# A change to a kernel

A Trainium2 kernel in raw Bass. Each change is traced through the code before it is run; then its result is given, and at the end why.

## The inputs

From the reference program:

~~~python
D_MODEL = 1024
BATCH = 1
SEQ = 512
DEPTH = 1
GRID_W = 64
CTX_LEN = 256
HY_WIDTH = 512
ML_HEADS = 4
ML_DK = 64
ML_DV = 128
ML_WIDTH = ML_HEADS * ML_DV
MIX_WIDTH = HY_WIDTH + ML_WIDTH
HY_COLS = 3 * HY_WIDTH
QK_COLS = ML_HEADS * ML_DK
N_GATES = 4 * ML_HEADS
ML_COLS = 2 * QK_COLS + 2 * ML_WIDTH + N_GATES
IN_COLS = HY_COLS + ML_COLS
SHORT_W = 3
FILTER_EMB = 33
FILTER_HIDDEN = 64
DECAY_TARGET = 1e-2
FAST_DECAY_PCT = 0.3
SLOW_DECAY_PCT = 1.5
CHUNK = 128
GATE_CAP = 15.0
N_EXPERTS = 16
EXPERT_FF = 2048
CAP_FACTOR = 2
EPS = 1e-6
kernel_name = 'hyena_mlstm_ec_moe_diffusion_block'
_drawn_inputs = setup_inputs
def setup_inputs(seed: int = 0) -> dict:
    key = jax.random.key(seed)
    ks = iter(jax.random.split(key, 40))
    def nrm(shape, scale):
        return scale * jax.random.normal(next(ks), shape, jnp.float32)
    D, E, F, H = D_MODEL, N_EXPERTS, EXPERT_FF, ML_HEADS
    f_bias = jnp.linspace(3.0, 6.0, H, dtype=jnp.float32)[None, :]
    ml_gate_b = jnp.concatenate([nrm((DEPTH, H), 0.1), f_bias + nrm((DEPTH, H), 0.1),
                                 nrm((DEPTH, H), 0.1), f_bias + nrm((DEPTH, H), 0.1)], axis=-1)
    return {
        'x': nrm((BATCH, SEQ, D), 1.0),
        'c': nrm((BATCH, D), 1.0),
        'ctx': nrm((BATCH, CTX_LEN, D), 1.0),
        'c_ctx': nrm((D,), 1.0),
        'w_mod': nrm((DEPTH, D, 6 * D), D ** -0.5),
        'b_mod': nrm((DEPTH, 6 * D), 0.01),
        'pre_norm1': 1.0 + nrm((DEPTH, D), 0.05),
        'post_norm1': 1.0 + nrm((DEPTH, D), 0.05),
        'pre_norm2': 1.0 + nrm((DEPTH, D), 0.05),
        'post_norm2': 1.0 + nrm((DEPTH, D), 0.05),
        'w_in': nrm((DEPTH, D, IN_COLS), D ** -0.5),
        'conv_w': nrm((DEPTH, SHORT_W, HY_COLS), SHORT_W ** -0.5),
        'conv_b': nrm((DEPTH, HY_COLS), 0.01),
        'filt_w1': nrm((DEPTH, FILTER_EMB, FILTER_HIDDEN), FILTER_EMB ** -0.5),
        'filt_b1': nrm((DEPTH, FILTER_HIDDEN), 0.1),
        'filt_w2': nrm((DEPTH, FILTER_HIDDEN, FILTER_HIDDEN), FILTER_HIDDEN ** -0.5),
        'filt_b2': nrm((DEPTH, FILTER_HIDDEN), 0.1),
        'filt_w3': nrm((DEPTH, FILTER_HIDDEN, FILTER_HIDDEN), FILTER_HIDDEN ** -0.5),
        'filt_b3': nrm((DEPTH, FILTER_HIDDEN), 0.1),
        'filt_w4': nrm((DEPTH, FILTER_HIDDEN, 2 * HY_WIDTH), 0.02),
        'filt_freq': 1.0 + nrm((DEPTH, FILTER_HIDDEN), 0.05),
        'hyena_bias': nrm((DEPTH, HY_WIDTH), 0.5),
        'ml_gate_b': ml_gate_b,
        'ml_norm': 1.0 + nrm((DEPTH, ML_WIDTH), 0.05),
        'w_out': nrm((DEPTH, MIX_WIDTH, D), MIX_WIDTH ** -0.5),
        'w_router': nrm((DEPTH, D, E), D ** -0.5),
        'w_exp_gate': nrm((DEPTH, E, D, F), D ** -0.5),
        'w_exp_up': nrm((DEPTH, E, D, F), D ** -0.5),
        'w_exp_down': nrm((DEPTH, E, F, D), F ** -0.5),
    }
def setup_inputs(seed=0):
    import zlib
    import numpy as np
    out = dict(_drawn_inputs(seed))
    spreads = {}
    factors = {'post_norm2': 2.71}
    for name, (base, spread) in spreads.items():
        noise = np.random.default_rng([zlib.crc32(name.encode()), seed]).standard_normal(out[name].shape)
        drawn = base * np.exp(spread * noise) if base else spread * noise
        out[name] = jnp.asarray(drawn.astype(out[name].dtype))
    for name, factor in factors.items():
        out[name] = (out[name] * factor).astype(out[name].dtype)
    return out
~~~

## The kernel

This version passes the check below. Parts that the changes do not touch are left out, as marked.

~~~python
import math
from contextlib import ExitStack
import numpy as np
import concourse.bass as bass
from concourse import mybir
F32 = mybir.dt.float32
ALU = mybir.AluOpType
ACT = mybir.ActivationFunctionType
AX = mybir.AxisListType
D, L, LC = 1024, 512, 256
P = 128
KD = D // P
NLT, NCT = L // P, LC // P
NTT = NLT + NCT
HY, DK, DV, NH = 512, 64, 128, 4
QK = NH * DK
GRID_W = 64
E, FF, CAP = 16, 2048, 64
# ... lines 19 to 23 left out
NSLOT, SLOTF = 8, 4096
CH = 512
# ... lines 26 to 30 left out
R_C, R_CC, R_PRE1, R_PRE2, R_BMOD = 0, 8, 16, 24, 32
R1_ROWS = 80
R_CW, R_CB, R_MLN, R_FB, R_FQ = 0, 36, 48, 52, 55
# ... lines 34 to 40 stand in the diff
    cst[:, C_ID:C_ID + P] = np.eye(P)
    cst[:, C_UP:C_UP + P] = i[:, None] <= i[None, :]
    cst[:, C_LO:C_LO + P] = i[:, None] >= i[None, :]
    cst[:, C_ONE:C_ONE + P] = 1.0
    cst[:, C_BF:C_BF + P] = np.where(i[:, None] <= i[None, :], 0.0, BIG)
# ... lines 46 to 51 stand in the diff
    quarter = D // 4
    omega = 1.0 / (10000.0 ** (np.arange(quarter, dtype=np.float64) / quarter))
    def emb(n):
        ang = np.arange(n, dtype=np.float64)[:, None] * omega[None, :]
        return np.concatenate([np.sin(ang), np.cos(ang)], axis=-1)
# ... lines 57 to 77 left out
    return {"cst": cst, "pos": pe, "zft": zft, "dl": dl, "dft": tiles(fwd), "idft": tiles(inv)}
# ... lines 79 to 84 left out
def block_kernel(nc, A, out):
    ctx = ExitStack()
    with ctx:
        def sb(name, cols, rows=P):
            return ctx.enter_context(nc.sbuf_tensor(name, [rows, cols], F32))
        def sem(name):
            return ctx.enter_context(nc.semaphore(name))
# ... lines 92 to 96 left out
        moe = sb("moe", 6144)
        fr = sb("fr", 3584)
        g2p = sb("g2p", D)
        cst = sb("cst_sb", C_COLS)
        col = sb("col", 620)
        ident = cst[:, C_ID:C_ID + P]
        ones = cst[:, C_ONE:C_ONE + P]
        x3 = xl[:, :].rearrange("p (c n) -> p c n", c=NLT)
# ... lines 105 to 111 left out
        epsc = col[:, 202:203]
# ... lines 113 to 115 left out
        ss2 = col[:, 332:336]
        sd2 = col[:, 336:340]
# ... lines 118 to 124 left out
        sy = col[:, 576:580]
        sdy = col[:, 580:584]
        ry = col[:, 584:588]
# ... lines 128 to 189 left out
        ssq = fr[:, 2580:2596]
        mrow = fr[:, 3072:3584]
        gt = moe[:, 3584:4352]
        xst = moe[:, 0:1024].rearrange("p (k n) -> p k n", k=KD)
# ... lines 194 to 206 stand in the diff
        wra = slot(2, 2304, 2560).rearrange("p (k e) -> p k e", k=KD)
        lgp = slot(2, 0, 512)
        junk = moe[:, 0:1024]
        x1t = yacc[:, :].rearrange("p (k t) -> p k t", k=KD)
        lg = fr[:, 512:576].rearrange("p (c e) -> p c e", c=NLT)
        mx4 = fr[:, 576:580]
# ... lines 213 to 220 left out
        thr = fr[:, 1728:1729]
# ... lines 222 to 228 left out
        shs = fr[:, 3200:3216]
        d_vec1, d_vec2, d_cst, d_filt = map(sem, ["d_vec1", "d_vec2", "d_cst", "d_filt"])
        d_taps, d_dft, d_inv, d_fw = map(sem, ["d_taps", "d_dft", "d_inv", "d_fw"])
        d_x, d_pos, d_ctx, d_row, d_gate, d_wr = map(sem, ["d_x", "d_pos", "d_ctx", "d_row", "d_gate", "d_wr"])
# ... lines 233 to 251 stand in the diff
        TILES = []
        for e2 in range(2):
            for q in range(4):
# ... lines 255 to 263 stand in the diff
        LOADS = [("m", 0, 0), ("m", 1, 1), ("m", 2, 0), ("m", 3, 1), ("i", 0, 0), ("i", 1, 1), ("i", 2, 0),
                 ("i", 3, 1), ("i", 4, 0), ("i", 5, 1), ("o", 0, 0), ("o", 1, 1)]
# ... lines 266 to 293 left out
        def _(sp):
# ... lines 295 to 309 left out
            def weight(n):
                kind, i, at = LOADS[n]
# ... lines 312 to 323 left out
                sp.dma_start(dst, src.rearrange("(k p) n -> p k n", p=P)).then_inc(d_w[at], 16)
            ROWS_BEHIND = {("i", 0): (0, 1), ("i", 1): (2, 3, 4, 5, 6, 7), ("i", 2): (8, 9, 10, 11, 12),
                           ("i", 3): (13, 14), ("i", 4): (15,)}
            def row_part(h):
                if h == 2:
                    sp.wait_ge(S["p_htl"], KD)
                if h >= 3:
                    sp.wait_ge(S["v_mod"], h - 2)
# ... lines 332 to 339 stand in the diff
                dst, loaded = slot(SLOT_OF[r]), d_ring[r]
                if first and i in OWN_HOME:
                    dst, loaded = OWN_HOME[i], d_home[list(OWN_HOME).index(i)]
                ex = 2 * pair + e2
                if kind == "d":
                    src = A["w_exp_down"][0, bass.ds(ex, 1), q * CH:(q + 1) * CH, :]
                    src = src.rearrange("o (p k) n -> p (o k) n", p=P)
                    dst = dst.rearrange("p (k n) -> p k n", k=4)
                else:
                    w = A["w_exp_gate" if kind == "g" else "w_exp_up"]
                    src = w[0, bass.ds(ex, 1), q * 2 * P:(q + 1) * 2 * P, :]
# ... lines 351 to 358 stand in the diff
                    sp.wait_ge(S["p_gu"], 16 * pair + 2 * st + (1 if kind == "g" else 2))
            for n in range(len(LOADS)):
                if n == 2:
                    sp.dma_start(cx, A["ctx"][0].rearrange("(c p) n -> p c n", p=P)).then_inc(d_ctx, 16)
                    sp.dma_start(x3, A["x"][0].rearrange("(c p) n -> p c n", p=P)).then_inc(d_x, 16)
# ... lines 364 to 398 left out
            for i in range(7, NTI - 1):
# ... lines 400 to 402 left out
                else:
                    expert_tile(i + NSLOT - (NTI - 1), 1)
            with sp.Fori(1, NPAIR - 1) as j:
                for i in range(NTI):
# ... lines 407 to 422 stand in the diff
            g.memset(vr2, 0.0).then_inc(S["g_ms"], 1)
            g.memset(brow, 0.0).then_inc(S["g_zero"], 1)
            g.memset(prow, 0.0).then_inc(S["g_zero"], 1)
            g.memset(moe[:, 5632:5888], 0.0).then_inc(S["g_zero"], 1)
            g.memset(epsc, EPS).then_inc(S["g_zero"], 1)
# ... lines 428 to 451 left out
            def combination(j, first):
# ... lines 453 to 459 left out
                for e2 in range(2):
                    af = afp[:, 4 * e2:4 * e2 + 4].rearrange("p (c o) -> p c o", o=1).to_broadcast([P, NLT, CAP])
                    g.tensor_tensor(pw[:, :, CAP * e2:CAP * e2 + CAP], peq[:, :, CAP * e2:CAP * e2 + CAP], af,
                                    ALU.mult).then_inc(S["g_sel"], 1)
            pool.wait_ge(S["v_slot"], 2)
            combination(0, True)
            pool.wait_ge(S["p_dn"], 8)
# ... lines 467 to 472 stand in the diff
            idn = ident
            users = {}
# ... lines 475 to 477 left out
            def upper(m):
                return ident[0:m, 0:m]
# ... lines 480 to 512 left out
            def weights(kind, i):
                n = [t[0:2] for t in LOADS].index((kind, i))
                at = LOADS[n][2]
# ... lines 516 to 729 left out
            def states(n0, n1):
                for n in range(n0, n1):
                    st, d = divmod(n, 2)
# ... lines 733 to 790 left out
            def numerators(n):
# ... lines 792 to 795 left out
                for i, h in enumerate(heads):
                    po = DK * (h % 2)
                    own = slice((h // 2) * (DV + 1), (h // 2 + 1) * (DV + 1))
# ... lines 799 to 870 left out
            def partial_logits(c):
                first = "v_h2" if c < NLT - 1 else "a_h2"
# ... lines 873 to 905 left out
            pe.wait_ge(S["v_wra"], 2)
# ... lines 907 to 909 left out
            mm(B[5][:, 0:E], ones, shs, start=True, stop=True).then_inc(S["p_g1"], 1)
            rows_turned(3)
            partial_logits(3)
# ... lines 913 to 919 stand in the diff
                x = tr(B[6 + c // 2][0:E, (c % 2) * P:(c % 2 + 1) * P], aft[:, c, :], idn)
                if c % 2:
                    x.then_inc(S["p_aft"], 1)
            gate_rows(1, 2, 0)
# ... lines 924 to 930 stand in the diff
            mm(ranks, cst[:, C_UP:C_UP + P], mke[:, :, 1:NSQ], start=True, stop=False)
            pe.wait_ge(S["v_mkt"], 2)
            before = sums.rearrange("p (e n) -> p e n", n=NSQ)[:, :, 0:NSQ - 1]
            mm(ranks, ones, before, start=False, stop=True).then_inc(S["p_rk"], 1)
            keep_busy(2, 1)
            pe.wait_ge(S["v_slot"], 2)
# ... lines 937 to 943 left out
            def gather_quarter(q, ks=(0, 1)):
                for k in ks:
                    for c in range(NLT):
                        if q == 0 and k == 0:
                            pe.wait_ge(S["v_slot"], 3 + c)
                        x = mm(B[FIRST_BANK[q]][:, k * P:(k + 1) * P], x3[:, c, pair_rows(2 * q + k)], psel[:, c, :],
                               start=(c == 0), stop=(c == NLT - 1))
                if ks[-1] == 1:
# ... lines 952 to 958 stand in the diff
                        return OWN_HOME[i]
                    n, r = divmod(ring_turn(i, first), NSLOT)
                    count = NTI // NSLOT * jm + NTI // NSLOT + n + 1
                    pe.wait_ge(d_ring[r], 16 * count)
                    return slot(SLOT_OF[r])
                def weights_turned():
                    pe.wait_ge(S["g_sel"], 2 * jm + 4)
                    for c in range(NLT):
                        x = tr(B[4][:, c * P:(c + 1) * P], pw[:, c, :], idn)
                    x.then_inc(S["p_pwt"], 1)
# ... lines 969 to 978 stand in the diff
                                gather_quarter(0)
                                gather_quarter(1, (0,))
                            elif q < 3:
                                gather_quarter(q + 1)
                            pe.wait_ge(S["a_xs" if q % 2 else "v_xs"], 2 * (q // 2) + 2)
                        if e2 == 0 and q == 0 and not first:
                            pe.wait_ge(S["v_xs"], 4 * jm + 8)
                        if e2 == 0 and q == 2 and not first:
                            pe.wait_ge(S["a_xs"], 4 * jm + 8)
# ... lines 988 to 995 stand in the diff
                                           start=(q == 0 and k == 0), stop=(q == 3 and k == 1))
                            x.then_inc(S["p_gu"], 1)
                        products(wg, 0)
# ... lines 999 to 1004 stand in the diff
                    for k in range(4):
                        x = tr(B[b][:, k * P:(k + 1) * P], hid[:, m, k:CH:4], idn)
# ... lines 1007 to 1043 stand in the diff
                else:
                    scatter(jm, range(0, 6))
# ... lines 1046 to 1058 stand in the diff
                    pe.wait_ge(S["v_yacc"], 8 * jm + 8)
                gather_half(jm, 1)
                pe.wait_ge(S["a_pwt"], jm + 2)
                turn(1, 0)
# ... lines 1063 to 1071 stand in the diff
                    if n == 0:
                        pe.wait_ge(S["a_pwt"], jm + 1)
                        pe.wait_ge(S["a_ye"], 4 * jm + 4)
                    if n >= 2:
                        pe.wait_ge(S["v_yacc"], 8 * jm + n - 1)
                    mm(B[6 + half][:, :], pwt[:, c, :], ye[:, half * CH:(half + 1) * CH],
                       start=True, stop=True).then_inc(S["p_sca"], 1)
            expert_pair(-1, True, False)
# ... lines 1080 to 1094 stand in the diff
            act.dma_start(zft[0:FEMB, :], A["zft"]).then_inc(d_filt, 16)
            act.dma_start(fw1[0:FEMB, :], A["filt_w1"][0]).then_inc(d_filt, 16)
            act.wait_ge(S["g_ms"], 1)
            for n, name in enumerate(("filt_b1", "filt_b2", "filt_b3", "filt_freq")):
                act.dma_start(vr2[R_FB + n:R_FB + n + 1, :].rearrange("p (h n) -> p h n", h=2),
                              A[name].unsqueeze(1).broadcast_to([1, 2, FH])).then_inc(d_vec2, 16)
# ... lines 1101 to 1103 left out
            def link(ins):
                done[0] += 1
                ins.then_inc(S["a_ch"], 1)
                act.wait_ge(S["a_ch"], done[0])
# ... lines 1108 to 1141 left out
            for k in range(KD):
                act.wait_ge(S["p_htl"], k + 1)
                a.activation(ht[:, k, LC:], B[htl_bank[k]][:, :], ACT.Identity, scale=aff1[:, 0, 0, k:k + 1],
                             bias=aff1[:, 0, 1, k:k + 1]).then_inc(S["a_htl"], 1)
# ... lines 1146 to 1182 left out
            def carried(n):
# ... lines 1184 to 1187 left out
                for d in range(2):
                    o = d * (DV + 1)
                    r = 32 * d + 4 * step_of(d, NCT + c) + h
                    a.activation(tot[:, h % 2, c, d, :], B[5 + 2 * (n % 2)][:, o:o + DV + 1], ACT.Copy,
                                 scale=ew[:, 0, r:r + 1]).then_inc(S["a_n2"], 1)
            def head_squares(h):
# ... lines 1194 to 1196 left out
                for c in range(NLT):
                    a.activation(usq[:, c, :], hsum[:, c, h * DV:(h + 1) * DV], ACT.Square,
                                 accum_out=ssq[:, NH * c + h:NH * c + h + 1]).then_inc(S["a_hq"], 1)
# ... lines 1200 to 1228 left out
            for c in range(NLT):
                act.wait_ge(S["p_ytr"], c + 1)
                for h in range(NH):
                    x = a.activation(ymt[:, h, c * P:(c + 1) * P], B[6 + c % 2][:, h * P:(h + 1) * P], ACT.Copy,
                                     scale=v2t[:, R_MLN + h:R_MLN + h + 1])
# ... lines 1234 to 1241 left out
            for c in range(NLT):
                for half in range(2):
# ... lines 1244 to 1247 left out
                    a.activation(junk[:, 0:CH], B[2 * c + half][:, :], ACT.Square,
                                 accum_out=(sy if half else sst)[:, c:c + 1]).then_inc(S["a_sy"], 1)
# ... lines 1250 to 1261 left out
                a.activation(sd2[:, c:c + 1], ss2[:, c:c + 1], ACT.Sqrt, scale=1.0 / D, bias=epsc).then_inc(S["a_ss2"], 1)
                if 1 <= c < 3:
                    x1_half(c - 1, 1)
                if c == 2:
# ... lines 1266 to 1272 stand in the diff
            for h in range(2):
                act.wait_ge(S["p_g1"], h + 4)
                a.activation(g2p[:, h * CH:(h + 1) * CH], B[h][:, :], ACT.Copy).then_inc(S["s_cp"], 1)
            def gathered(j):
                act.wait_ge(S["p_xs"], 2 * j + 3)
                for k in range(4):
                    a.activation(xst[:, 4 + k, :], B[7][:, k * P:(k + 1) * P], ACT.Identity,
                                 scale=aff2[:, 0, 4 + k:5 + k], bias=aff2[:, 1, 4 + k:5 + k]).then_inc(S["a_xs"], 1)
            def expert_pair(j, last):
                def silu(e2):
                    act.wait_ge(S["p_gu"], 16 * j + 8 * e2 + 7)
                    for m in range(2):
                        a.activation(sil[:, m, :], B[m][:, :], ACT.Silu).then_inc(S["a_sil"], 1)
                def weights_turned():
                    act.wait_ge(S["p_pwt"], j + 1)
# ... lines 1288 to 1307 stand in the diff
                weights_turned()
                gathered(j + 1)
                results(1)
            for q in (1, 3):
                act.wait_ge(S["p_xs"], q + 1)
                for k in range(2):
                    dk = 2 * q + k
                    a.activation(xst[:, dk, :], B[FIRST_BANK[q]][:, k * P:(k + 1) * P], ACT.Identity,
                                 scale=aff2[:, 0, dk:dk + 1], bias=aff2[:, 1, dk:dk + 1]).then_inc(S["a_xs"], 1)
# ... lines 1317 to 1333 stand in the diff
            done = [0]
            def link(ins):
                done[0] += 1
                ins.then_inc(S["v_ch"], 1)
                dve.wait_ge(S["v_ch"], done[0])
            def stt(out_, in0, sc, in1, op0, op1):
                return v.scalar_tensor_tensor(out=out_, in0=in0, scalar=sc, in1=in1, op0=op0, op1=op1)
# ... lines 1341 to 1474 left out
            for d in range(2):
                o = d * NTT * 16
                src = B[1][:, o:o + NTT * 16].rearrange("p (s n) -> p s n", s=NTT)[:, :, 8 * d:8 * d + 8]
                bias = gb[:, 8 * d:8 * d + 8].unsqueeze(1).broadcast_to([P, NTT, 8])
# ... lines 1479 to 1551 left out
                    v.tensor_copy(g1p[:, h * CH:(h + 1) * CH], B[h][:, :]).then_inc(S["s_cp"], 1)
            gate_row(0)
            def states(n0, n1):
                for n in range(n0, n1):
                    st, d = divmod(n, 2)
# ... lines 1557 to 1696 left out
            for c in range(NLT):
# ... lines 1698 to 1719 left out
                    v.tensor_reduce(shs, shp.rearrange("p k e -> p e k"), AX.X, ALU.add).then_inc(S["v_wra"], 1)
# ... lines 1721 to 1725 left out
                    x1_half(c - 1, 0)
                if c == 2:
# ... lines 1728 to 1739 stand in the diff
            link(v.tensor_copy(wkb[0:E, :], B[6][0:E, 0:2 * P]))
            dve.wait_ge(S["a_aft"], 1)
            for r in range(CAP // 8):
# ... lines 1743 to 1745 left out
                if r < CAP // 8 - 1:
                    link(v.match_replace(out=nxt[0:halves, :], in_to_replace=top8, in_values=cur[0:halves, :], imm_value=-1.0))
# ... lines 1748 to 1761 stand in the diff
            dve.wait_ge(S["v_slot"], 2)
            def selection(j):
                v.tensor_copy(slp, slotm[:, bass.ds(2 * j, 2), :].rearrange("p e c -> p (e c)")).then_inc(S["v_sel"], 1)
# ... lines 1765 to 1775 left out
            def gathered(j):
                dve.wait_ge(S["p_xs"], 2 * j + 4)
                for k in range(4):
                    v.tensor_scalar(xst[:, k, :], B[6][:, k * P:(k + 1) * P], aff2[:, 0, k:k + 1], aff2[:, 1, k:k + 1],
                                    ALU.mult, ALU.add).then_inc(S["v_xs"], 1)
            def scattered(jm, n):
                c, half = divmod(n, 2)
# ... lines 1783 to 1797 stand in the diff
                hidden(0, 1)
                if not first:
                    for n in range(1, 2 * NLT):
                        scattered(jm, n)
# ... lines 1802 to 1807 stand in the diff
                turned_hidden(1)
                if not last:
                    gathered(jm + 2)
# ... lines 1811 to 1815 left out
            for q in (0, 2):
                if q == 2:
                    selection(0)
                dve.wait_ge(S["p_xs"], q + 1)
                for k in range(2):
                    dk = 2 * q + k
                    v.tensor_scalar(xst[:, dk, :], B[FIRST_BANK[q]][:, k * P:(k + 1) * P], aff2[:, 0, dk:dk + 1],
                                    aff2[:, 1, dk:dk + 1], ALU.mult, ALU.add).then_inc(S["v_xs"], 1)
            expert_pair(-1, True, False)
# ... lines 1825 to 1850 stand in the diff
         "w_exp_down"]
def kernel(**inputs):
# ... lines 1853 to 1863 left out
~~~

## The check

Each version is built for the chip and then run in the instruction-level simulator with its race detector on. The run must end, and the outputs must be finite and agree with the reference within bounds. A version can fail by a data race, a semaphore race, a deadlock, NaN or inf, wrong values, a read of memory that it has not written, or a refusal by the build. The simulator fills memory that was never written with NaN and refuses most reads of bytes that still belong to an earlier tile. The race detector takes semaphore waits and drains, with what follows from them, as order. Queue order serves between TensorE's matmuls and transposes, except in the row-tile case below; on another engine it does not order a compute instruction's write after an earlier compute instruction's read, whatever the distance. It also counts as data races, when nothing orders them, two engines on one PSUM bank and 32-partition quadrant, reads included; two matmuls from different row tiles of one tiling mode into one bank and quadrant; and two Pool instructions in which different Q7 cores both read or both write the same 16 partitions, the cores being counted from each operand's start partition. A wait on an engine's compute instruction covers its earlier compute instructions. Most reads of SBUF or PSUM bytes last written under another tensor's name are refused, padding included.

## Change 1, to the kernel above

~~~diff
--- before.py
+++ after.py
@@ -34,7 +34,8 @@
 R2_ROWS = 56
 C_ID, C_UP, C_LO, C_ONE, C_BF, C_BB, C_IO, C_TC = 0, 128, 256, 384, 512, 640, 768, 832
 C_SUM = 836
-C_COLS = 852
+C_TOK, C_HALF = 852, 856
+C_COLS = 857
 def shape_constants():
     i = np.arange(P)
     cst = np.zeros((P, C_COLS), np.float32)
@@ -46,6 +47,8 @@
     cst[:, C_BB:C_BB + P] = np.where(i[:, None] >= i[None, :], 0.0, BIG)
     cst[:, C_IO:C_IO + CAP] = np.arange(1, CAP + 1)[None, :]
     cst[:, C_SUM:C_SUM + E] = i[:, None] % 32 == np.arange(E)[None, :]
+    cst[:, C_TOK:C_TOK + NLT] = 2 * (i[:, None] + P * np.arange(NLT)[None, :])
+    cst[:, C_HALF] = i >= CAP
     tpos = np.linspace(0.0, 1.0, L, dtype=np.float32)
     by_residue = np.concatenate([np.arange(r, L, 4) for r in RESIDUES])
     cst[:, C_TC:C_TC + NLT] = -tpos[by_residue].reshape(NLT, P).T
@@ -194,13 +197,19 @@
         sil = moe[:, 1024:2048].rearrange("p (b n) -> p b n", b=2)
         hid = moe[:, 2048:3072].rearrange("p (b n) -> p b n", b=2)
         hdt = moe[:, 3072:4096].rearrange("p (b n) -> p b n", b=2)
-        hdl = moe[:, 0:1024].rearrange("p (b n) -> p b n", b=2)
         ye = moe[:, 4096:5120]
         psel = moe[:, 5120:5632].rearrange("p (c n) -> p c n", c=NLT)
         pw = fr[:, 2048:2560].rearrange("p (c n) -> p c n", c=NLT)
         pwt = moe[:, 5632:6144].rearrange("p (c n) -> p c n", c=NLT)
         peq = fr[:, 0:512].rearrange("p (c n) -> p c n", c=NLT)
         y3 = yacc[:, :].rearrange("p (c n) -> p c n", c=NLT)
+        rowid = ctx.enter_context(nc.sbuf_tensor("rowid", [P, 1], mybir.dt.uint32))
+        g2c = fr[:, 512:1024]
+        x1c = fr[:, 1024:1536]
+        rowy = fr[:, 1536:2048]
+        pairsum = fr[:, 3072:3200]
+        wlast = fr[:, 3200:3201]
+        ssl, sdl, rsl = fr[:, 3201:3202], fr[:, 3202:3203], fr[:, 3203:3204]
         OWN_HOME = {6: moe[:, 1024:5120], 23: yacc[:, :]}
         B = [ctx.enter_context(nc.psum_tensor(f"B{i}", [P, 512], F32)) for i in range(8)]
         wr = slot(2, 2048, 2176).rearrange("p (k e) -> p k e", k=KD)
@@ -233,19 +242,22 @@
         d_home = [sem(f"d_home{i}") for i in range(3)]
         d_w = [sem(f"d_w{i}") for i in range(2)]
         d_ring = [sem(f"d_ring{i}") for i in range(NSLOT)]
-        d_out = sem("d_out")
+        d_out, d_rows = map(sem, ["d_out", "d_rows"])
+        X1_ROWS, SLOT_ROWS, Y_ROWS, FOLDED = 1, 2, 3, 4
+        G2_HALVES, X1_COPIED, ROW_NUMBERS, SLOT_WEIGHTS, GATED, LAST_ROWS = 2, 3, 4, 5, 5, 10
+        ALL_ROOTS, LAST_SQUARES, LAST_ROOT = 5, 6, 7
         names = ["p_vt", "p_fil", "p_kf", "p_ksp", "p_w", "p_modt", "p_g1", "p_htl", "p_htc", "p_gt",
                  "p_gtr", "p_dec", "p_lgp", "a_lgp", "p_hy", "p_utr", "p_qk", "p_kc", "p_ktr", "p_v",
                  "p_st", "p_o", "p_usp", "p_inv", "p_sc", "p_mb", "p_num", "p_ytr", "p_y", "p_h2", "p_lg",
-                 "p_aft", "p_th", "p_rk", "p_xs", "p_gu", "p_pwt", "p_ht", "p_dn", "p_sca", "v_ch",
+                 "p_aft", "p_rk", "p_xs", "p_gu", "p_pwt", "p_ht", "p_dn", "p_sca", "v_ch",
                  "v_vt", "v_mod", "v_arg", "v_hpm", "v_kf", "v_mrow", "v_aff", "v_grow", "v_xn", "v_htc", "v_cpad",
                  "v_gsum", "v_sel", "v_x", "v_ew", "v_cs", "v_at", "v_cum", "v_m", "v_mt",
                  "v_conv", "v_ksp", "v_usp", "a_hq", "v_fws", "v_kc", "v_st", "v_cx", "v_inv", "v_d", "v_sw", "v_tot", "v_hs", "v_hn", "v_x1",
-                 "v_wra", "v_h2", "v_ye", "a_aft", "v_sub", "v_aft", "v_th", "v_mkt", "v_slot", "v_xs", "v_hid",
+                 "v_wra", "v_h2", "v_tail", "a_aft", "v_aft", "v_th", "v_mkt", "v_slot", "v_xs", "v_hid",
                  "v_hdt", "v_yacc", "v_res", "s_cp", "a_ch", "a_th", "a_fil", "a_dec", "a_ksp", "a_ss",
                  "a_std", "a_htl", "a_gt", "a_lf", "a_ew", "a_us", "a_qk", "a_ktr", "a_v", "a_o", "a_usp",
                  "a_e", "a_n2", "a_sq", "a_yt", "a_sy", "a_sdy", "a_ss2", "a_h2", "a_exp", "a_xs", "a_sil",
-                 "a_pwt", "a_ye", "a_hdt", "a_fsd", "g_ms", "g_zero", "g_kw", "g_sel", "g_cp"]
+                 "a_pwt", "a_ye", "a_hdt", "a_tail", "p_tail", "g_ms", "g_zero", "g_kw", "g_sel", "g_cp"]
         S = {n: sem(n) for n in names}
         SLOT_OF = [3, 7, 6, 5, 0, 1, 4, 2]
         NPAIR = E // 2
@@ -255,9 +267,6 @@
                 TILES += [("g", 4 * e2 + q), ("u", 4 * e2 + q)]
             TILES += [("d", 4 * e2 + q) for q in range(4)]
         NTI = len(TILES)
-        LAST = [t for t in TILES if t[0] != "d"] + [t for t in TILES if t[0] == "d"]
-        SCATTER_BANK = [6, 7, 0, 1, 4, 3, 5, 2]
-        LAST_DOWN = 2
         FIRST_BANK = [6, 7, 4, 5]
         def ring_turn(i, first):
             return i - sum(n < i for n in OWN_HOME) if first else i - len(OWN_HOME)
@@ -332,8 +341,8 @@
                 r, k = divmod(h, KD)
                 sp.dma_start(ROW_HOME[h % 3], w_mod[k * P:(k + 1) * P, (r + 1) * 2048:(r + 2) * 2048])\
                     .then_inc(d_home[h % 3], 16)
-            def expert_tile(i, pair, order=TILES):
-                kind, st = order[i]
+            def expert_tile(i, pair):
+                kind, st = TILES[i]
                 e2, q = divmod(st, 4)
                 first = isinstance(pair, int) and pair == 0
                 r = ring_turn(i, first) % NSLOT
@@ -351,8 +360,8 @@
                     src = src.rearrange("o (p k) n -> p (o k) n", p=P)
                     dst = dst.rearrange("p (k n) -> p k n", k=2)
                 sp.dma_start(dst, src).then_inc(loaded, 16)
-            def used(i, pair, order=TILES):
-                kind, st = order[i]
+            def used(i, pair):
+                kind, st = TILES[i]
                 if kind == "d":
                     sp.wait_ge(S["p_dn"], 8 * pair + st + 1)
                 else:
@@ -407,16 +416,12 @@
                     used(i, j)
                     expert_tile((i + NSLOT) % NTI, j if i + NSLOT < NTI else j + 1)
             for i in range(NTI - NSLOT):
-                used(i, NPAIR - 1, LAST)
-                expert_tile(i + NSLOT, NPAIR - 1, LAST)
-            for c in range(NLT - 1):
+                used(i, NPAIR - 1)
+                expert_tile(i + NSLOT, NPAIR - 1)
+            for c in range(NLT):
                 sp.wait_ge(S["v_res"], c + 1)
                 sp.dma_start(out[0, c * P:(c + 1) * P, :], y3[:, c, :]).then_inc(d_out, 16)
-            for half in range(2):
-                h = slice(half * CH, (half + 1) * CH)
-                sp.wait_ge(S["v_res"], NLT + half)
-                sp.dma_start(out[0, (NLT - 1) * P:L, h], y3[:, NLT - 1, h]).then_inc(d_out, 16)
-            sp.wait_ge(d_out, 16 * (NLT + 1))
+            sp.wait_ge(d_out, 16 * NLT)
         @block.gpsimd
         def _(pool):
             g = nc.gpsimd
@@ -467,6 +472,12 @@
             g.memset(yacc[:, :], 0.0).then_inc(S["g_ms"], 1)
             with pool.Fori(1, NPAIR) as j:
                 combination(j, False)
+            pool.wait_ge(S["v_tail"], ROW_NUMBERS)
+            pool.wait_ge(d_out, 16 * NLT)
+            pool.wait_ge(S["v_tail"], LAST_ROWS)
+            g.indirect_dma_start(out.rearrange("o l (h n) -> (o l h) n", h=2), bass.IndirectOffsetOnAxis(ap=rowid[:, 0:1], axis=0),
+                                 rowy, None).then_inc(d_rows, 16)
+            pool.wait_ge(d_rows, 16)
         @block.tensor
         def _(pe):
             mm, tr = nc.tensor.matmul, nc.tensor.transpose
@@ -913,7 +924,7 @@
             keep_busy(0, 1)
             logits(3)
             keep_busy(0, 1)
-            pe.wait_ge(S["v_aft"], 1)
+            pe.wait_ge(S["v_aft"], 2)
             take(6)
             take(7)
             for c in range(NLT):
@@ -924,7 +935,7 @@
             keep_busy(2, 7)
             pe.wait_ge(S["v_th"], 1)
             take(1)
-            tr(B[1][:, 0:E], thr[0:E, :].to_broadcast([E, P]), upper(E)).then_inc(S["p_th"], 1)
+            tr(B[1][:, 0:E], thr[0:E, :].to_broadcast([E, P]), upper(E)).then_inc(S["p_rk"], 1)
             pe.wait_ge(S["v_mkt"], 1)
             take(0)
             ranks = B[0][:, 0:2 * NLT * E].rearrange("p (e n) -> p e n", e=E)
@@ -952,7 +963,7 @@
                     x.then_inc(S["p_xs"], 1)
             def expert_pair(jm, first, last):
                 def ring_tile(kind, st):
-                    i = (LAST if last else TILES).index((kind, st))
+                    i = TILES.index((kind, st))
                     if first and i in OWN_HOME:
                         n = list(OWN_HOME).index(i)
                         pe.wait_ge(d_home[n], 16 * (len(range(n, NROW, 3)) + 1))
@@ -969,10 +980,10 @@
                 def gate_up(e2):
                     for q in range(4):
                         if last and e2 == 1 and q == 1:
-                            pe.wait_ge(S["v_yacc"], 8 * jm + 8)
-                            weights_turned()
-                        if last and e2 == 1 and q in (2, 3):
-                            accumulator(q - 2)
+                            last_slots()
+                            first_scatter()
+                        if last and e2 == 1 and q == 3:
+                            last_rows()
                         wg = ring_tile("g", 4 * e2 + q).rearrange("p (k n) -> p k n", k=2)
                         if e2 == 0 and first:
                             if q == 0:
@@ -988,8 +999,6 @@
                         def products(w, up):
                             for k in range(2):
                                 for n in range(4):
-                                    if last and e2 == 1 and (q, k, n, up) == (0, 0, 2, 1):
-                                        pe.wait_ge(S["a_hdt"], 2 * jm + 4)
                                     rows = slice(CAP, P) if n % 2 else slice(0, CAP)
                                     x = mm(B[2 * up + n // 2][rows, :], xst[:, 2 * q + k, CAP * e2:CAP * (e2 + 1)],
                                            w[:, k, n * CH:(n + 1) * CH],
@@ -999,6 +1008,38 @@
                         if e2 == 0 and first and q == 0:
                             gather_quarter(1, (1,))
                         products(ring_tile("u", 4 * e2 + q).rearrange("p (k n) -> p k n", k=2), 1)
+                def last_slots():
+                    pe.wait_ge(S["a_pwt"], jm + 2)
+                    for w, src in enumerate((peq, pw)):
+                        for c in range(NLT):
+                            of = C_TOK + c if w == 0 else C_ONE
+                            for half in range(2):
+                                x = mm(B[4][CAP * half:CAP * (half + 1), w:w + 1], src[:, c, CAP:P], cst[:, of:of + 1],
+                                       start=(c == 0), stop=(c == NLT - 1))
+                    x.then_inc(S["p_tail"], 1)
+                def last_x1():
+                    pe.wait_ge(S["v_yacc"], 8 * jm + 8)
+                    for c in range(NLT):
+                        for half in range(2):
+                            x = mm(B[7][CAP * half:CAP * (half + 1), :], peq[:, c, CAP:P], x3[:, c, half * CH:(half + 1) * CH],
+                                   start=(c == 0), stop=(c == NLT - 1))
+                    x.then_inc(S["p_tail"], 1)
+                def first_scatter():
+                    pe.wait_ge(S["a_ye"], 4 * jm + 6)
+                    pe.wait_ge(S["v_tail"], X1_COPIED)
+                    for n in range(2 * NLT):
+                        c, half = divmod(n, 2)
+                        if n >= 2:
+                            pe.wait_ge(S["v_yacc"], 8 * (jm + 1) + n - 1)
+                        mm(B[6 + half][:, :], pwt[0:CAP, c, :], ye[0:CAP, half * CH:(half + 1) * CH],
+                           start=True, stop=True).then_inc(S["p_sca"], 1)
+                def last_rows():
+                    pe.wait_ge(S["v_yacc"], 8 * (jm + 2))
+                    for c in range(NLT):
+                        for half in range(2):
+                            x = mm(B[5][CAP * half:CAP * (half + 1), :], peq[:, c, CAP:P], y3[:, c, half * CH:(half + 1) * CH],
+                                   start=(c == 0), stop=False)
+                    x.then_inc(S["p_tail"], 1)
                 def turn(e2, m):
                     pe.wait_ge(S["v_hid"], 4 * jm + 4 + 2 * e2 + m + 1)
                     b = 3 if m else 4
@@ -1007,37 +1048,25 @@
                     x.then_inc(S["p_ht"], 1)
                 def down(e2):
                     turned = S["v_hdt" if e2 else "a_hdt"]
-                    src = hdl if last and e2 else hdt
                     own = last and e2 == 1
-                    bank = LAST_DOWN if own else 5
                     for q in range(4):
                         if q % 2 == 0:
                             pe.wait_ge(turned, 2 * jm + 2 + q // 2 + 1)
-                        if q == 0 and not (first and e2 == 0) and not own:
+                        if q == 0 and not (first and e2 == 0):
                             pe.wait_ge(S["a_ye"], 4 * jm + 4 + 2 * e2)
                         wd = ring_tile("d", 4 * e2 + q).rearrange("p (k n) -> p k n", k=4)
                         at = CAP if q % 2 else 0
                         for k in range(4):
                             for half in range(2):
-                                x = mm(B[bank][CAP * half:CAP * (half + 1), :],
-                                       src[:, q // 2, k * P + at:k * P + at + CAP],
+                                x = mm(B[5][CAP * half:CAP * (half + 1), :],
+                                       hdt[:, q // 2, k * P + at:k * P + at + CAP],
                                        wd[:, k, half * CH:(half + 1) * CH],
-                                       start=(q == 0 and k == 0), stop=(q == 3 and k == 3))
+                                       start=(q == 0 and k == 0 and not own), stop=(q == 3 and k == 3))
                         x.then_inc(S["p_dn"], 1)
-                        if last and e2 == 0 and q == 0:
-                            pe.wait_ge(S["a_pwt"], jm + 2)
-                            turn(1, 0)
                         if last and e2 == 0 and q == 1:
-                            turn(1, 1)
-                            accumulator(2)
+                            last_x1()
                         if last and e2 == 0 and q == 2:
-                            accumulator(3)
-                        if own and q == 0:
-                            accumulator(4)
-                        if own and q == 2:
-                            accumulator(5)
-                            pe.wait_ge(S["a_ye"], 4 * jm + 6)
-                            accumulator(6)
+                            weights_turned()
                 gate_up(0)
                 if first:
                     turn(0, 0)
@@ -1046,13 +1075,14 @@
                     turn(0, 0)
                     scatter(jm, range(6, 8))
                 turn(0, 1)
+                down(0)
+                gate_up(1)
                 if last:
-                    gate_up(1)
-                    down(0)
+                    pe.wait_ge(S["v_tail"], SLOT_WEIGHTS)
+                    turn(1, 0)
+                    turn(1, 1)
                     down(1)
                     return
-                down(0)
-                gate_up(1)
                 weights_turned()
                 pe.wait_ge(S["v_sel"], 4 * jm + 12)
                 if not first:
@@ -1063,9 +1093,6 @@
                 gather_half(jm, 0)
                 turn(1, 1)
                 down(1)
-            def accumulator(n):
-                c, half = divmod(n, 2)
-                mm(B[SCATTER_BANK[n]][:, :], idn, y3[:, c, half * CH:(half + 1) * CH], start=True, stop=False)
             def scatter(jm, ns):
                 for n in ns:
                     c, half = divmod(n, 2)
@@ -1080,15 +1107,9 @@
             with pe.Fori(0, NPAIR - 2) as jm:
                 expert_pair(jm, False, False)
             expert_pair(NPAIR - 2, False, True)
-            pe.wait_ge(S["a_ye"], 4 * NPAIR - 1)
-            for n in range(2 * NLT):
-                c, half = divmod(n, 2)
-                if n == 1:
-                    pe.wait_ge(S["v_ye"], 1)
-                if n == 4:
-                    accumulator(7)
-                mm(B[SCATTER_BANK[n]][:, :], pwt[:, c, :], ye[:, half * CH:(half + 1) * CH],
-                   start=False, stop=True).then_inc(S["p_sca"], 1)
+            pe.wait_ge(S["v_tail"], G2_HALVES)
+            pe.wait_ge(S["a_tail"], LAST_SQUARES)
+            mm(B[6][:, 0:1], pairsum, ssl, start=True, stop=True).then_inc(S["p_tail"], 1)
         @block.scalar
         def _(act):
             a = nc.scalar
@@ -1266,7 +1287,7 @@
                     partial_copied(0)
                     x1_half(2, 1)
             partial_copied(3)
-            act.wait_ge(S["v_sub"], 1)
+            act.wait_ge(S["v_aft"], 1)
             a.activation(lg, lg, ACT.Exp).then_inc(S["a_exp"], 1)
             act.wait_ge(S["p_aft"], 2)
             a.activation(wkb[32:32 + E, :], B[7][0:E, 0:2 * P], ACT.Copy).then_inc(S["a_aft"], 1)
@@ -1288,20 +1309,26 @@
                     a.activation(pwt, B[4][:, :].rearrange("p (c n) -> p c n", c=NLT), ACT.Copy).then_inc(S["a_pwt"], 1)
                 def results(e2):
                     act.wait_ge(S["p_dn"], 8 * j + 4 * e2 + 4)
-                    own = last and e2 == 1
-                    for half in range(1 if own else 2):
+                    for half in range(2):
                         a.activation(ye[CAP * e2:CAP * (e2 + 1), half * CH:(half + 1) * CH],
-                                     B[LAST_DOWN if own else 5][CAP * half:CAP * (half + 1), :], ACT.Copy).then_inc(S["a_ye"], 1)
+                                     B[5][CAP * half:CAP * (half + 1), :], ACT.Copy).then_inc(S["a_ye"], 1)
+                def final_squares():
+                    for c in range(NLT):
+                        act.wait_ge(S["v_yacc"], 8 * NPAIR - 8 + 2 * c + 2)
+                        a.activation(sil.rearrange("p b n -> p (b n)"), y3[:, c, :], ACT.Square,
+                                     accum_out=ss2[:, c:c + 1]).then_inc(S["a_tail"], 1)
+                        act.wait_ge(S["a_tail"], c + 1)
+                    a.activation(sd2, ss2, ACT.Sqrt, scale=1.0 / D, bias=epsc).then_inc(S["a_tail"], 1)
                 silu(0)
                 for m in range(2):
                     act.wait_ge(S["p_ht"], 4 * j + m + 1)
                     a.activation(hdt[:, m, :], B[3 if m else 4][:, :], ACT.Copy).then_inc(S["a_hdt"], 1)
                 if last:
                     weights_turned()
+                    results(0)
+                    final_squares()
                     silu(1)
                     a.activation(sdy[:, 0:1], epsc, ACT.Sqrt)
-                    results(0)
-                    results(1)
                     return
                 results(0)
                 silu(1)
@@ -1317,17 +1344,10 @@
             with act.Fori(0, NPAIR - 1) as j:
                 expert_pair(j, False)
             expert_pair(NPAIR - 1, True)
-            for n in range(2 * NLT):
-                c, half = divmod(n, 2)
-                act.wait_ge(S["v_yacc"], 8 * (NPAIR - 1) + n + 1)
-                a.activation(sil[:, half, :], B[SCATTER_BANK[n]][:, :], ACT.Square,
-                             accum_out=(sy if half else ss2)[:, c:c + 1]).then_inc(S["a_sy"], 1)
-                act.wait_ge(S["a_sy"], 2 * NLT + n + 1)
-                if half == 0:
-                    link(a.activation(ss2[:, c:c + 1], ss2[:, c:c + 1], ACT.Identity, scale=1.0 / D, bias=epsc))
-                else:
-                    a.activation(sd2[:, c:c + 1], sy[:, c:c + 1], ACT.Sqrt, scale=1.0 / D, bias=ss2[:, c:c + 1])\
-                        .then_inc(S["a_fsd"], 1)
+            act.wait_ge(S["p_dn"], 8 * NPAIR)
+            a.activation(sil[:, 0, :], B[5][:, :], ACT.Square, accum_out=ssl).then_inc(S["a_tail"], 1)
+            act.wait_ge(S["p_tail"], FOLDED)
+            a.activation(sdl, B[6][:, 0:1], ACT.Sqrt, scale=1.0 / D, bias=epsc).then_inc(S["a_tail"], 1)
         @block.vector
         def _(dve):
             v = nc.vector
@@ -1728,12 +1748,12 @@
                     x1_half(2, 0)
             link(scaled_logits(NLT - 1))
             link(v.tensor_reduce(mx4, lg, AX.X, ALU.max))
-            v.tensor_tensor(lg, lg, mx4.unsqueeze(2).broadcast_to([P, NLT, E]), ALU.subtract).then_inc(S["v_sub"], 1)
+            v.tensor_tensor(lg, lg, mx4.unsqueeze(2).broadcast_to([P, NLT, E]), ALU.subtract).then_inc(S["v_aft"], 1)
             dve.wait_ge(S["a_exp"], 1)
             link(v.tensor_reduce(sm4, lg, AX.X, ALU.add))
             link(v.reciprocal(rc4, sm4))
             v.tensor_tensor(aft, lg, rc4.unsqueeze(2).broadcast_to([P, NLT, E]), ALU.mult).then_inc(S["v_aft"], 1)
-            dve.wait_ge(S["v_aft"], 1)
+            dve.wait_ge(S["v_aft"], 2)
             v.tensor_copy(affr, aft.rearrange("p c e -> p e c")).then_inc(S["v_slot"], 1)
             halves = 32 + E
             dve.wait_ge(S["p_aft"], 1)
@@ -1748,14 +1768,14 @@
             link(v.tensor_copy(lows[0:E, :], tops[32:32 + E, ::-1]))
             link(v.tensor_tensor(best[0:E, :], tops[0:E, :], lows[0:E, :], ALU.max))
             v.tensor_reduce(thr[0:E, :], best[0:E, :], AX.X, ALU.min).then_inc(S["v_th"], 1)
-            dve.wait_ge(S["p_th"], 1)
+            dve.wait_ge(S["p_rk"], 1)
             least = B[1][:, 0:E].unsqueeze(1).broadcast_to([P, NLT, E])
             tiles_of = mke[:, :, 1:NSQ].rearrange("p e (w c) -> p w c e", w=2)
             v.tensor_tensor(tiles_of[:, 0, :, :], aft, least, ALU.is_gt)
             v.tensor_tensor(tiles_of[:, 1, :, :], aft, least, ALU.is_equal).then_inc(S["v_mkt"], 1)
             dve.wait_ge(S["v_mkt"], 1)
             v.tensor_tensor_scan(sums, keep, mks, 0.0, ALU.mult, ALU.add).then_inc(S["v_mkt"], 1)
-            dve.wait_ge(S["p_rk"], 1)
+            dve.wait_ge(S["p_rk"], 2)
             link(v.tensor_tensor(rk2, B[0][:, 0:2 * NLT * E].rearrange("p (e w c) -> p e w c", e=E, w=2),
                                  mke[:, :, 1:NSQ].rearrange("p e (w c) -> p e w c", w=2), ALU.mult))
             v.tensor_tensor(slotm, rk2[:, :, 0, :], rk2[:, :, 1, :], ALU.add).then_inc(S["v_slot"], 1)
@@ -1783,15 +1803,29 @@
                 dve.wait_ge(S["p_sca"], 8 * jm + n + 1)
                 dst = y3[:, c, half * CH:(half + 1) * CH]
                 v.tensor_tensor(dst, dst, B[6 + half][:, :], ALU.add).then_inc(S["v_yacc"], 1)
+            def all_but_last():
+                dve.wait_ge(S["v_yacc"], 8 * NPAIR)
+                dve.wait_ge(S["p_tail"], Y_ROWS)
+                for c in range(NLT):
+                    dve.wait_ge(S["a_tail"], c + 1)
+                    v.tensor_tensor(y3[:, c, :], y3[:, c, :], g2p[:, :], ALU.mult).then_inc(S["v_tail"], 1)
+                dve.wait_ge(S["a_tail"], ALL_ROOTS)
+                link(v.reciprocal(ry, sd2))
+                for c in range(NLT):
+                    dve.wait_ge(S["v_tail"], GATED + c + 1)
+                    stt(y3[:, c, :], y3[:, c, :], ry[:, c:c + 1], x3[:, c, :], ALU.mult, ALU.add).then_inc(S["v_res"], 1)
             def expert_pair(jm, first, last):
                 def hidden(e2, m):
                     if m == 0:
                         dve.wait_ge(S["p_gu"], 16 * jm + 16 + 8 * e2 + 8)
                     dve.wait_ge(S["a_sil"], 4 * jm + 4 + 2 * e2 + m + 1)
+                    if last and e2 == 1:
+                        stt(hid[:, m, :], sil[:, m, :], wlast, B[2 + m][:, :], ALU.mult, ALU.mult).then_inc(S["v_hid"], 1)
+                        return
                     v.tensor_tensor(hid[:, m, :], sil[:, m, :], B[2 + m][:, :], ALU.mult).then_inc(S["v_hid"], 1)
                 def turned_hidden(m):
                     dve.wait_ge(S["p_ht"], 4 * jm + 4 + 2 + m + 1)
-                    v.tensor_copy((hdl if last else hdt)[:, m, :], B[3 if m else 4][:, :]).then_inc(S["v_hdt"], 1)
+                    v.tensor_copy(hdt[:, m, :], B[3 if m else 4][:, :]).then_inc(S["v_hdt"], 1)
                 hidden(0, 0)
                 if not first:
                     scattered(jm, 0)
@@ -1802,6 +1836,16 @@
                 if not last:
                     dve.wait_ge(S["g_sel"], 2 * jm + 4)
                     selection(jm + 2)
+                else:
+                    dve.wait_ge(S["p_tail"], X1_ROWS)
+                    v.tensor_copy(x1c, B[7][:, :]).then_inc(S["v_tail"], 1)
+                    dve.wait_ge(S["p_tail"], SLOT_ROWS)
+                    v.tensor_scalar(rowid[:, 0:1], B[4][:, 0:1], cst[:, C_HALF:C_HALF + 1], None, ALU.add).then_inc(S["v_tail"], 1)
+                    v.tensor_copy(wlast, B[4][:, 1:2]).then_inc(S["v_tail"], 1)
+                    for n in range(2 * NLT):
+                        scattered(jm + 1, n)
+                    all_but_last()
+                    dve.wait_ge(S["v_tail"], SLOT_WEIGHTS)
                 for m in range(2):
                     hidden(1, m)
                 turned_hidden(0)
@@ -1825,26 +1869,18 @@
             dve.wait_ge(S["g_ms"], 2)
             with dve.Fori(0, NPAIR - 2) as jm:
                 expert_pair(jm, False, False)
+            dve.wait_ge(S["s_cp"], 4)
+            for half in range(2):
+                r = slice(CAP * half, CAP * (half + 1))
+                v.tensor_copy(g2c[r, :], g2p[r, half * CH:(half + 1) * CH])
+                v.tensor_tensor(pairsum[:, CAP * half:CAP * (half + 1)], ident[:, 0:CAP], ident[:, CAP:P], ALU.add).then_inc(S["v_tail"], 1)
             expert_pair(NPAIR - 2, False, True)
-            dve.wait_ge(S["p_dn"], 8 * NPAIR)
-            v.tensor_copy(ye[CAP:P, CH:2 * CH], B[LAST_DOWN][CAP:P, :]).then_inc(S["v_ye"], 1)
-            def gated(c):
-                for half in range(2):
-                    n, h = 2 * c + half, slice(half * CH, (half + 1) * CH)
-                    dve.wait_ge(S["p_sca"], 8 * (NPAIR - 1) + n + 1)
-                    v.tensor_tensor(y3[:, c, h], B[SCATTER_BANK[n]][:, :], g2p[:, h], ALU.mult).then_inc(S["v_yacc"], 1)
-            def result(c):
-                dve.wait_ge(S["v_yacc"], 8 * (NPAIR - 1) + 2 * c + 2)
-                dve.wait_ge(S["a_fsd"], c + 1)
-                link(v.reciprocal(ry[:, c:c + 1], sd2[:, c:c + 1]))
-                for h in (slice(0, D),) if c < NLT - 1 else (slice(0, CH), slice(CH, D)):
-                    stt(y3[:, c, h], y3[:, c, h], ry[:, c:c + 1], x3[:, c, h], ALU.mult, ALU.add).then_inc(S["v_res"], 1)
-            dve.wait_ge(S["s_cp"], 4)
-            gated(0)
-            for c in range(1, NLT):
-                gated(c)
-                result(c - 1)
-            result(NLT - 1)
+            dve.wait_ge(S["v_tail"], G2_HALVES)
+            dve.wait_ge(S["a_tail"], LAST_SQUARES)
+            link(v.tensor_tensor(rowy, B[5][:, :], g2c, ALU.mult))
+            dve.wait_ge(S["a_tail"], LAST_ROOT)
+            link(v.reciprocal(rsl, sdl))
+            stt(rowy, rowy, rsl, x1c, ALU.mult, ALU.add).then_inc(S["v_tail"], 1)
 NAMES = ["x", "c", "ctx", "c_ctx", "w_mod", "b_mod", "pre_norm1", "post_norm1", "pre_norm2", "post_norm2",
          "w_in", "conv_w", "conv_b", "filt_w1", "filt_b1", "filt_w2", "filt_b2", "filt_w3", "filt_b3", "filt_w4",
          "filt_freq", "hyena_bias", "ml_gate_b", "ml_norm", "w_out", "w_router", "w_exp_gate", "w_exp_up",
~~~

### Trace

1. The hunks in order.
- Constants: columns `C_TOK` (twice the token number) and `C_HALF`; `C_COLS` 857.
- Buffers: `hdl` removed; new `rowid` (uint32), and in `fr`: `g2c` 512:1024, `x1c` 1024:1536, `rowy` 1536:2048, `pairsum` 3072:3200, `wlast`, `ssl`, `sdl`, `rsl` 3200:3204.
- Semaphores: `d_rows`, `v_tail`, `a_tail`, `p_tail` added; `p_th` folded into `p_rk`, `v_sub` into `v_aft`; `v_ye`, `a_fsd` removed.
- SP: `LAST` order dropped; four stores on `d_out`.
- Pool: indirect scatter of `rowy` into `out`.
- PE: `last_slots` (B4), `last_x1` (B7), `first_scatter` (B6, B7), `last_rows` (B5); down(1) of the last pair without `start`; final matmul into B6.
- ACT: `final_squares`, tail Square and Sqrt.
- DVE: `all_but_last`, `wlast` in `hidden`, `g2c`, `pairsum`, tail.

2. Merged semaphores. `v_aft`: the subtract gives 1, ACT waits 1; the multiply follows `a_exp` and gives 2, PE and DVE wait 2. `p_rk`: the transpose gives 1; the rank matmul follows `v_mkt` 2, which follows DVE's wait for 1. Each wait has one possible source.

3. Counts, last pair, jm = 6. `v_yacc` is 56 after scattered(6, 0..7) and 64 after scattered(7, ·). `p_sca` runs 57..64, matching `8 * jm + n + 1` with jm = 7. `a_ye`: j = 0..6 give 28, results(0) gives 30 = `4 * jm + 6`. down(1) waits `4*6+4+2` = 30. `v_tail`: pairsum 1, 2; x1c 3; rowid 4; wlast 5; gated 6..9; last stt 10. `a_tail`: squares 1..4, root 5, Square 6, Sqrt 7. `p_tail`: `last_x1` 1 (in down(0)), `last_slots` 2, `last_rows` 3, fold 4. All agree with the constants.

4. Deadlock? PE order: down(0) with `last_x1` (needs `v_yacc` 56, given from `p_sca` 56, earlier in the pair) and `weights_turned` after q = 2. ACT: `weights_turned` waits `p_pwt` 8, then results(0) waits `p_dn` 60; PE reaches q = 3 without ACT. `last_slots` waits `a_pwt` 8. `first_scatter` waits `a_ye` 30 and `v_tail` 3; DVE then needs `p_tail` 2, already given, and scatters. `last_rows` waits `v_yacc` 64; `all_but_last` waits `p_tail` 3 and `a_tail`, which needs only `v_yacc`. silu(1) follows. SP now loads in `TILES` order, as PE consumes. No cycle appears.

5. B4. Does `weights_turned` overwrite B4 while ACT copies it to `hdt`? down(0) q = 0 waited `a_hdt` 15 and q = 2 waited 16, both copies. `last_slots` waits `a_pwt` 8, the ACT read. turn(1, 0) waits `v_tail` 5, behind both DVE reads. In `last_slots`, w = 1's `start` clears the bits in bank and quadrants; the Trainium skill, PSUM — Partial Sum Buffer, states that only bits are cleared, so column 0 keeps its finished sum. The halves lie in different quadrants.

6. B6, B7. `last_x1` waits `v_yacc` 56, the last DVE read of B7; ACT's `gathered` read is behind `a_xs` 32 in gate_up(0). `first_scatter` waits `v_tail` 3, the `x1c` copy. Trip n = 2 waits 57, DVE's read of B6 at n = 0; n = 7 waits 62. Its matmuls have K = 64, all from partition 0, one row tile. The final B6 write follows `v_yacc` 64.

7. B5. `last_rows` writes after `a_ye` 30. `start=(c == 0)` per half clears quadrants 0-1 and 2-3 separately; down(1) accumulates on set bits, and nothing else starts in B5 between. At the tail ACT reads B5 after `p_dn` 64; DVE reads it after `a_tail` 6, so the engines do not meet.

8. `y3`. ACT's square c waits `v_yacc` 58 + 2c. DVE's in-place multiply waits `v_yacc` 64, `p_tail` 3 (PE's read) and `a_tail` c + 1. The stt waits `v_tail` 6 + c, SP waits `v_res`. The Pool scatter waits `d_out` 64 before overwriting rows. The memset of `yacc` lies behind `g_ms` 2.

9. `sil`. `final_squares` writes it after DVE's hidden(0, 1) read: `v_yacc` 58 is a later DVE instruction and covers it. Squares are chained by `a_tail`; silu(1) follows the wait for 4. The tail Square follows `p_dn` 64, behind `v_hid`. The Sqrt reads `ss2` after that chain. In the last pair, `sdy[:, 0:1]` is only written.

10. DVE neighbours. `g2c` copies half 0 and 1 carry no increment; `v_tail` 2 is a later instruction than both and DVE waits for it before the read. `pairsum` is read by PE after `v_tail` 2. `wlast` is read after `v_tail` 5. `rowy`: link, link, stt. `x1c` is covered by the waits on `v_tail` 6..9. `ry` is linked; its earlier readers lie behind many DVE self-waits. Old tenants of `fr`: `lg`, `mx4`, `thr`, `shs` are finished before the expert loop. The homes of `slotm`, `slp`, `afp`, `affr` are in lines left out. If `slp` lay in 512:1024, the `g2c` write follows selection(7) and gathered(7), which is behind `p_xs` 18 and so behind the `psel` build. Pool reads `peq` and `afp` in combination(7); `g_sel` 16 reached DVE in trip jm = 5? That trip waits `2*5+4` = 14, so the Pool's last read of `afp` is not ordered with the `g2c` and `pairsum` writes by DVE's own waits; a conflict needs `afp` in those columns, which the printed lines do not show.

11. `hdt` replaces `hdl`. DVE writes it after `p_ht` 31, which follows down(0)'s matmul reads in PE order; ACT's writes precede those reads. `peq` for pair 7 is ordered through `g_sel` 16 in `weights_turned`; for `last_x1`, earlier, through `v_sel` 32 waited in trip jm = 5, and selection(7) is the last writer stage shown.

12. Values. Each slot's column of `peq` picks one token, so B4 column 0 holds 2·token, plus `C_HALF` gives row 2·token + half of the 1024 × 512 view, at most 1023, exact in fp32, distinct if the 64 slots are full. `wlast` scales `hid` by the slot weight; partitions p and p + 64 carry the same slot, matching the gate/up layout `rows`. B5 holds accumulated y plus weighted down output; `pairsum[k, m]` is 1 where k and m agree mod 64, so the fold sums both halves' squares. `first_scatter` uses `pwt[0:CAP]`, expert 14, with `ye[0:CAP]`.

13. Legality. Each DVE instruction has at most one PSUM tensor input; the `wlast` pointer starts at partition 0 like `sil`. The `g2c` copy keeps partitions. The indirect DMA is on GpSimd, as the Trainium skill, DMA: Bandwidth & Descriptors, requires, with unique indices. The fp32 to uint32 output is arithmetic, not raw-bit. SBUF grows by 20 bytes plus one small tensor; semaphores number four added, four removed.

14. Weighing. No fault follows from the printed lines. The remaining risk is in the unseen `fr` layout and the indirect DMA's form. The riskiest new access is the scatter over rows already stored, closed by `pool.wait_ge(d_out, 16 * NLT)` and `v_tail` 10. The forecast is a pass.

Verdict before the run: it passes the check (chance of passing: 66 in 100).

### Result

The version passed the check. It also gave the right result on a Trainium2 chip.

## Why change 1 passed

A near version failed with a data race:

~~~text
PsumBankConflict: PSUM bank conflict (core 0): DVE READ(B5) and the earlier Activation READ(B5) both use PSUM bank 5, partitions 0-31, and nothing orders them: the earlier instruction is Activation instruction #300 and engine DVE is only synchronized with Activation instructions through #298.
Prior Instruction I-2946 : ACT Activation wait:S[p_dn]>=64 out=[dt.float32@moe_set+1024:[[6144, 128], [1, 512]], dt.float32@fr_set+3201:[[3584, 128], [1, 1]]] in=[dt.float32@B5_set:[[512, 128], [1, 512]], 0, 1, 0] func=ActivationFunctionType.Square  update:S[a_tail]++1
[cut]
~~~

From that version to this one (the hunks that bear on the fault; 6 others are left out):

~~~diff
--- before.py
+++ after.py
@@ -1876,6 +1876,6 @@
                 v.tensor_tensor(pairsum[:, CAP * half:CAP * (half + 1)], ident[:, 0:CAP], ident[:, CAP:P], ALU.add).then_inc(S["v_tail"], 1)
             expert_pair(NPAIR - 2, False, True)
-            dve.wait_ge(S["p_dn"], 8 * NPAIR)
             dve.wait_ge(S["v_tail"], G2_HALVES)
+            dve.wait_ge(S["a_tail"], LAST_SQUARES)
             link(v.tensor_tensor(rowy, B[5][:, :], g2c, ALU.mult))
             dve.wait_ge(S["a_tail"], LAST_ROOT)
~~~

The tightest place is B5 at the tail. Two engines read the whole bank after the last down matmul. ACT runs `a.activation(sil[:, 0, :], B[5][:, :], ACT.Square, accum_out=ssl)` and DVE runs `v.tensor_tensor(rowy, B[5][:, :], g2c, ALU.mult)`.

The near version released both on `p_dn` 64. Its message names I-2946 by that wait and by its outputs `moe_set+1024` (`sil`) and `fr_set+3201` (`ssl`). DVE was ordered only through ACT #298, likely the second Silu of `silu(1)`, while the Square is #300.

The rule comes from the Trainium skill, PSUM — Partial Sum Buffer: two engines on one bank and quadrant at once raise `PSUM_COLLISION`, reads against reads included, and readers can get wrong data. The message agrees with it.

This version replaces the wait with `dve.wait_ge(S["a_tail"], LAST_SQUARES)`. Four squares and one root give 5, so only the B5 Square makes 6. That Square follows `act.wait_ge(S["p_dn"], 8 * NPAIR)`, so the matmul results stay ordered before DVE's read.

The `p_dn` wait also stood in the kernel before the change. It was safe there because ACT read `B[LAST_DOWN]` on partitions 0-63 and DVE on `CAP:P`, which are different quadrants.

The trace in hindsight. Step 7 decided it: "DVE reads it after `a_tail` 6, so the engines do not meet", with the count from step 3. Step 14 ranked the indirect scatter as the riskiest access, while the near run failed on B5.

Steps 9 to 11 rested partly on left-out lines: other uses of `sdy`, the homes of `slp` and `afp`, and the writer of `peq`. The pass settles step 10's doubt about `afp` against `g2c` and `pairsum` for the race detector. The build and the chip run settle the form of the indirect DMA and the uint32 `rowid`.

To carry over. When a change makes ScalarE and VectorE read the same PSUM bank on overlapping quadrants, check that waits, directly or through another engine, order one reader after the other. A shared wait on the producing matmul orders neither reader against the other.
